# A change to a kernel

A Trainium2 kernel in Tile. Each change is traced through the code before it is run; then its result is given, and at the end why.

## The inputs

From the reference program:

~~~python
D_MODEL = 1024
BATCH = 1
SEQ = 512
DEPTH = 2
CTX_LEN = 256
GRID_W = 64
N_MIXERS = 4
D_FF = 4 * D_MODEL
NORM_EPS = 1e-6
ROPE_THETA = 10000.0
CONV_W = 4
CONV_PAD = (2, 1)
CHUNK = 64
GDN_QK_HEADS = 8
GDN_V_HEADS = 16
GDN_HEAD_DIM = 128
GDN_KEY_DIM = GDN_QK_HEADS * GDN_HEAD_DIM
GDN_VALUE_DIM = GDN_V_HEADS * GDN_HEAD_DIM
GDN_CONV_DIM = 2 * GDN_KEY_DIM + GDN_VALUE_DIM
GDN_IN_DIM = GDN_CONV_DIM + GDN_VALUE_DIM + 4 * GDN_V_HEADS
RET_HEADS = 4
RET_DK = 256
RET_DV = 512
RET_KEY_DIM = RET_HEADS * RET_DK
RET_VALUE_DIM = RET_HEADS * RET_DV
RET_IN_DIM = 2 * RET_KEY_DIM + 2 * RET_VALUE_DIM
LRU_WIDTH = 1280
LRU_BLOCKS = 10
LRU_BLOCK_W = LRU_WIDTH // LRU_BLOCKS
LRU_C = 8.0
SWA_Q_HEADS = 16
SWA_KV_HEADS = 4
SWA_GROUP = SWA_Q_HEADS // SWA_KV_HEADS
SWA_HEAD_DIM = 64
SWA_WINDOW = 128
SWA_BLOCK = 128
SWA_Q_DIM = SWA_Q_HEADS * SWA_HEAD_DIM
SWA_KV_DIM = SWA_KV_HEADS * SWA_HEAD_DIM
SWA_IN_DIM = SWA_Q_DIM + 2 * SWA_KV_DIM
~~~

The reference program's inputs, by name, type and shape:

~~~text
x: float32 [1, 512, 1024]
c: float32 [1, 1024]
ctx: float32 [1, 256, 1024]
c_ctx: float32 [1024]
norm_mix_g: float32 [2, 1024]
norm_ffn_g: float32 [2, 1024]
w_mod: float32 [2, 1024, 6144]
b_mod: float32 [2, 6144]
w_ff1: float32 [2, 1024, 4096]
w_ff2: float32 [2, 4096, 1024]
norm_out_g: float32 [1024]
gdn_w_in: float32 [1, 1024, 6208]
gdn_conv_w: float32 [1, 4, 4096]
gdn_a_log: float32 [1, 2, 16]
gdn_dt_bias: float32 [1, 2, 16]
gdn_norm_g: float32 [1, 128]
gdn_w_out: float32 [1, 2048, 1024]
ret_w_in: float32 [1, 1024, 6144]
ret_decay_logit: float32 [1, 2, 4]
ret_norm_g: float32 [1, 2048]
ret_w_out: float32 [1, 2048, 1024]
lru_w_in: float32 [0, 1024, 2560]
lru_conv_w: float32 [0, 4, 1280]
lru_conv_b: float32 [0, 1280]
lru_w_gate: float32 [0, 2, 10, 128, 256]
lru_b_gate: float32 [0, 2, 10, 256]
lru_lambda: float32 [0, 2, 1280]
lru_w_out: float32 [0, 1280, 1024]
swa_w_in: float32 [0, 1024, 1536]
swa_sink: float32 [0, 16]
swa_w_out: float32 [0, 1024, 1024]
~~~

## The kernel

This version passes the check below. Parts that the changes do not touch are left out, as marked.

~~~python
import math
import itertools
from contextlib import ExitStack
import concourse.bass as bass
import concourse.tile as tile
from concourse import mybir
from concourse.masks import make_identity
from concourse._compat import with_exitstack
F32 = mybir.dt.float32
F32R = mybir.dt.float32r
AF = mybir.ActivationFunctionType
ALU = mybir.AluOpType
PSUM = bass.MemoryType.PSUM
DRAM = bass.MemoryType.DRAM
D = 1024
NC_T = 256
NL_T = 512
T = NC_T + NL_T
NT = T // 128
DFF = 4096
EPS = 1e-6
NCH = 6
CH = 128
NEG = -1.0e30
YD = 1
PRI = 300
PS = 250
P2 = 400
ZN = (6,)
GATE = 6
SC0 = (3, 4)
RG = 2
WP = 200
ORDER0 = ((0,), (1,), (2, 3), (4, 5))
GROUPS = [(0, 1), (3, 4), (2, 5)]
class Trunk:
    def __init__(self, ctx, tc, ins, out, dbg):
        self.ctx, self.tc, self.nc = ctx, tc, tc.nc
        self.i, self.out, self.dbg = ins, out, dbg or {}
    def pool(self, es, name, bufs=1, **kw):
        if kw.get("space") is not DRAM:
            kw.setdefault("reuse_waits", "tile")
        return es.enter_context(self.tc.tile_pool(name=name, bufs=bufs, **kw))
    def split(self, hi, lo, src, scale=None):
        nc = self.nc
        if scale is None:
            nc.scalar.activation(out=hi, in_=src, func=AF.Copy)
            nc.vector.tensor_tensor(out=lo, in0=src, in1=hi.bitcast(F32), op=ALU.subtract)
        else:
            nc.scalar.activation(out=hi, in_=src, func=AF.Copy, scale=scale)
            nc.vector.scalar_tensor_tensor(
                out=lo, in0=src, scalar=scale, in1=hi.bitcast(F32), op0=ALU.mult, op1=ALU.subtract
            )
    def w_cols(self, src, parts=2):
        n = 8 // parts
        res = []
        for h in range(parts):
            raw = self.wraw.tile([128, n, 128], F32, tag="raw", name="raw")
# ... lines 59 to 63 left out
            hl = self.whl.tile([128, 2, n, 128], F32R, tag="hl", name="hl")
# ... lines 65 to 67 left out
    def w_block(self, w, row, col):
        raw = self.wraw.tile([128, 2, 512], F32, tag="raw", name="raw")
        self.nc.sync.dma_start(
            out=raw, in_=w[row:row + 256, col:col + 512].rearrange("(k p) f -> p k f", p=128))
        hl = self.whl.tile([128, 2, 2, 512], F32R, tag="hl", name="hl")
        self.split(hl[:, 0], hl[:, 1], raw)
        return hl
    def gemm_t(self, ps, w, xt, t0, n):
        nc = self.nc
        for k in range(8):
            for i, (a, b) in enumerate(((0, 0), (0, 1), (1, 0))):
                nc.tensor.matmul(
                    ps, lhsT=w(a, k), rhs=xt[:, b, k, t0:t0 + n],
                    start=(k == 0 and i == 0), stop=(k == 7 and i == 2))
    def setup(self):
        nc, ctx = self.nc, self.ctx
        self.const = self.pool(ctx, "const")
        self.dram = self.pool(ctx, "dram", space=DRAM)
        self.ident = self.const.tile([128, 128], F32, name="ident")
        make_identity(nc, self.ident)
        self.ones = self.const.tile([128, 2], F32, name="ones")
        nc.vector.memset(self.ones, 1.0)
        self.mhalf = self.const.tile([128, 1], F32, name="mhalf")
        nc.vector.memset(self.mhalf, -0.5)
        self.onr = self.const.tile([128, 128], F32R, name="onr")
        nc.vector.tensor_copy(self.onr, self.ones[:, 0:1].to_broadcast([128, 128]))
        self.cst = self.const.tile([128, 16], F32, name="cst")
        self.modd = self.dram.tile([2, 2, 6 * D], F32, name="modd")
        self.xd = [self.dram.tile([T, D], F32, name=f"xd{n}") for n in range(2)]
        self.strips = self.dram.tile([4, 128, 896 + 640], F32, name="strips")
        self.xt = self.const.tile([128, 2, 8, T], F32R, name="xt")
    def rsq(self, out, in_):
        self.nc.gpsimd.tensor_tensor(
            out=out, in0=in_, in1=self.mhalf[:in_.shape[0]].to_broadcast(list(in_.shape)), op=ALU.pow
        )
    def mod_start(self, mp, pps, tag):
        nc = self.nc
        crow = mp.tile([16, 128], F32, name="crow")
        nc.sync.dma_start(out=crow[0:8], in_=self.i["c"].rearrange("o (k p) -> (o k) p", p=128))
        nc.sync.dma_start(out=crow[8:16], in_=self.i["c_ctx"].rearrange("(k p) -> k p", p=128))
        cs = mp.tile([40, 128], F32, name="cs")
# ... lines 109 to 111 left out
        ps = pps.tile([128, 40], F32, tag=tag, name="cps")
        nc.tensor.transpose(ps, cs, self.ident[:40, :40])
        nc.vector.tensor_copy(self.cst, ps[:, 0:16])
        col = mp.tile([128, 3, 8], F32, name="col")
# ... lines 116 to 118 left out
    def mod_cols(self, mp, pps, tags, col, xr):
        nc = self.nc
        vec = mp.tile([128, 2, 8, 2], F32, name="vec")
        for q in range(4):
            for ch in (1, 0):
                raw = mp.tile([128, 8, 256], F32, tag="mraw", name="mraw", bufs=4)
                c0 = ch * D + q * 256
                nc.sync.dma_start(
                    out=raw, in_=self.i["w_mod"][0, :, c0:c0 + 256].rearrange("(k p) f -> p k f", p=128))
                pr = pps.tile([2, 256], F32, tag=tags[ch], name="mps")
                for k in range(8):
                    nc.tensor.matmul(pr, lhsT=self.cst[:, k:16:8], rhs=raw[:, k], start=(k == 0), stop=(k == 7))
                row = mp.tile([2, 256], F32, tag="mrow", name="mrow", bufs=2)
                nc.scalar.activation(out=row, in_=pr, func=AF.Copy)
                ps = pps.tile([128, 2, 2], F32, tag="pp", name="mtps")
                for j in range(2):
                    nc.tensor.transpose(ps[:, j], row[:, j * 128:(j + 1) * 128], self.ident[0:2, 0:2])
                for j in range(2):
                    k = 2 * q + j
                    if ch:
                        nc.vector.tensor_scalar(
                            out=vec[:, 1, k], in0=ps[:, j], scalar1=col[:, 1, k:k + 1], scalar2=col[:, 2, k:k + 1],
                            op0=ALU.add, op1=ALU.mult)
                    else:
                        nc.vector.tensor_scalar(
                            out=vec[:, 0, k], in0=ps[:, j], scalar1=col[:, 0, k:k + 1], scalar2=None, op0=ALU.add)
                yield
            if q:
                self.mod_apply(vec, q - 1, xr)
        self.mod_apply(vec, 3, xr)
    def mod_apply(self, vec, q, xr):
        nc = self.nc
        for k in (2 * q, 2 * q + 1):
            hi, lo = self.xt[:, 0, k], xr[:, k]
            for v, t0, n in ((0, NC_T, NL_T), (1, 0, NC_T)):
                sh, sc = vec[:, 0, k, v:v + 1], vec[:, 1, k, v:v + 1]
                nc.scalar.activation(
                    out=hi[:, t0:t0 + n], in_=lo[:, t0:t0 + n], func=AF.Identity, scale=sc, bias=sh)
                nc.vector.tensor_scalar(
                    out=lo[:, t0:t0 + n], in0=lo[:, t0:t0 + n], scalar1=sc, scalar2=sh,
                    op0=ALU.mult, op1=ALU.add)
            nc.vector.tensor_tensor(
                out=self.xt[:, 1, k], in0=lo, in1=hi.bitcast(F32), op=ALU.subtract)
    def mod_part(self, mp, pps, ptag, l, ch, n, n_v, nk, eng=None, rb=1):
        nc = self.nc
        eng = eng or nc.vector
        col = ch * D + n * 256
        accs = [mp.tile([128, 256], F32, tag=f"ma{v}", name=f"ma{v}") for v in range(n_v)]
        for f in range(8 // nk):
            raw = mp.tile([128, nk, 256], F32, tag="mraw", name="mraw", bufs=rb)
            nc.sync.dma_start(
                out=raw,
                in_=self.i["w_mod"][l, f * nk * 128:(f + 1) * nk * 128, col:col + 256].rearrange(
                    "(k p) f -> p k f", p=128))
            for k in range(nk):
                for v in range(n_v):
                    c = self.cst[:, v * 8 + f * nk + k:v * 8 + f * nk + k + 1]
                    if f == 0 and k == 0:
                        eng.tensor_scalar(
                            out=accs[v], in0=raw[:, k], scalar1=c, scalar2=None, op0=ALU.mult)
                    else:
                        eng.scalar_tensor_tensor(
                            out=accs[v], in0=raw[:, k], scalar=c, in1=accs[v], op0=ALU.mult, op1=ALU.add)
        yield
        hls = []
        for v in range(n_v):
            hl = mp.tile([128, 2, 256], F32R, tag=f"mhl{v}", name="mhl")
            with self.after("ACT", "DVE"):
                self.split(hl[:, 0], hl[:, 1], accs[v])
            hls.append(hl)
        yield
        for v in range(n_v):
            hl = hls[v]
            ps = pps.tile([128, 256], F32, tag=ptag, name="mps2")
            with self.after("PE"):
                for a in range(2):
                    nc.tensor.matmul(ps, lhsT=self.onr, rhs=hl[:, a], start=(a == 0), stop=(a == 1))
            m = mp.tile([128, 256], F32, tag=f"ma{v}", name="mb")[0:1]
            nc.sync.dma_start(out=m, in_=self.i["b_mod"][l:l + 1, col:col + 256])
            nc.vector.tensor_tensor(out=m, in0=ps[0:1], in1=m, op=ALU.add)
            nc.sync.dma_start(out=self.modd[l, v:v + 1, col:col + 256], in_=m)
    def mod_rows(self, mp, pps, ptag, l, ch, n):
        nc = self.nc
        col = ch * D + n * 128
        m = mp.tile([2, 128], F32, tag="mrow", name="mrow")
        nc.sync.dma_start(out=m, in_=self.i["b_mod"][l:l + 1, col:col + 128].partition_broadcast(2))
        raw = mp.tile([128, 8, 128], F32, tag="mraw", name="mraw")
        nc.sync.dma_start(out=raw, in_=self.i["w_mod"][l, :, col:col + 128].rearrange("(k p) f -> p k f", p=128))
        yield
        ps = pps.tile([128, 128], F32, tag=ptag, name="mps2")
        with self.after("PE"):
            for k in range(8):
                g = 32 * (k % 4)
                nc.tensor.matmul(
                    ps[g:g + 2], lhsT=self.cst[:, k:k + 9:8], rhs=raw[:, k],
                    start=(k < 4), stop=(k >= 4), tile_position=(0, g))
        for g in range(4):
            nc.vector.tensor_tensor(out=m, in0=ps[32 * g:32 * g + 2], in1=m, op=ALU.add)
        nc.sync.dma_start(out=self.modd[l, :, col:col + 128], in_=m)
    def bcast(self, pool, tag, ap, bufs=None):
        t = pool.tile([128, D], F32, tag=tag, name=tag, **({"bufs": bufs} if bufs else {}))
        self.nc.sync.dma_start(out=t, in_=ap.partition_broadcast(128))
        return t
    def norm_vecs(self, pool, l, g, sh, sc, n_v):
        nc = self.nc
        gb = self.bcast(pool, "gb", g)
        res = []
        for v in range(n_v):
            a = self.bcast(pool, f"nsc{v}", self.modd[l, v, sc * D:(sc + 1) * D])
            nc.vector.scalar_tensor_tensor(out=a, in0=a, scalar=1.0, in1=gb, op0=ALU.add, op1=ALU.mult)
            b = pool.tile([128, 8], F32, tag=f"nsh{v}", name="nsh")
            nc.sync.dma_start(out=b, in_=self.modd[l, v, sh * D:(sh + 1) * D].rearrange("(k p) -> p k", p=128))
            res.append((a, b))
        return res
    def norm_stat(self, pool, x):
        nc = self.nc
        junk = pool.tile([128, D], F32, tag="njunk", name="njunk")
        ms = pool.tile([128, 1], F32, tag="nms", name="nms", bufs=4)
        nc.scalar.activation(out=junk, in_=x, func=AF.Square, accum_out=ms)
        r = pool.tile([128, 1], F32, tag="nr", name="nr", bufs=4)
        nc.vector.tensor_scalar(out=r, in0=ms, scalar1=1.0 / D, scalar2=EPS, op0=ALU.mult, op1=ALU.add)
        self.rsq(r, r)
        return r, junk
    def norm_t(self, pool, pps, ptag, x, vec, t0, r=None):
        nc, xt = self.nc, self.xt
        if r is None:
            r, xn = self.norm_stat(pool, x)
        else:
            xn = pool.tile([128, D], F32, tag="njunk", name="njunk")
        nc.vector.scalar_tensor_tensor(out=xn, in0=x, scalar=r, in1=vec[0], op0=ALU.mult, op1=ALU.mult)
        for half in range(2):
            ps = pps.tile([128, 4, 128], F32, tag=ptag, name="nps")
            for k in range(4):
                nc.tensor.transpose(ps[:, k, :], xn[:, (half * 4 + k) * 128:(half * 4 + k + 1) * 128], self.ident)
            for k in range(4):
                b = vec[1][:, half * 4 + k:half * 4 + k + 1]
                hi, lo = (xt[:, n, half * 4 + k, t0:t0 + 128] for n in range(2))
                nc.scalar.activation(out=hi, in_=ps[:, k], func=AF.Identity, bias=b)
                nc.vector.scalar_tensor_tensor(
                    out=lo, in0=ps[:, k], scalar=b, in1=hi.bitcast(F32), op0=ALU.add, op1=ALU.subtract)
    def src_x(self, t):
        if t < 2:
            return self.i["ctx"][0, t * 128:(t + 1) * 128, :]
        return self.i["x"][0, (t - 2) * 128:(t - 1) * 128, :]
    def layer0_mix(self):
        nc = self.nc
        es_a = ExitStack()
        es_b = ExitStack()
        self.psg = self.pool(es_a, "psg", space=PSUM)
        self.gc = ("gl", 2)
        psk = self.pool(es_a, "psk", space=PSUM)
        self.wraw = self.pool(es_a, "wraw0", bufs=2)
        self.whl = self.pool(es_a, "whl0", bufs=3)
        keep = self.pool(es_a, "keep")
        with ExitStack() as es:
            npool = self.pool(es, "n0", bufs=2)
            mpool = self.pool(es, "m0")
            wpool = self.pool(es, "m1")
            col = self.mod_start(mpool, psk, "kk0")
            raw = mpool.tile([128, 8, T], F32, name="xraw")
            def x_tile(t):
                x = npool.tile([128, D], F32, tag="x0", name="x0", bufs=3)
                nc.sync.dma_start(out=x, in_=self.src_x(t))
                r, xn = self.norm_stat(npool, x)
                nc.vector.tensor_scalar(out=xn, in0=x, scalar1=r, scalar2=None, op0=ALU.mult)
                for half in range(2):
                    ps = psk.tile([128, 4, 128], F32, tag=("uo0", "uo1")[half], name="nps")
                    for k in range(4):
                        nc.tensor.transpose(ps[:, k, :], xn[:, (half * 4 + k) * 128:(half * 4 + k + 1) * 128], self.ident)
                    dst = raw[:, half * 4:half * 4 + 4, t * 128:(t + 1) * 128]
                    if half:
                        nc.scalar.activation(out=dst, in_=ps, func=AF.Copy)
                    else:
                        nc.vector.tensor_copy(dst, ps)
            mods = self.mod_cols(wpool, psk, ("kk0", "kk1"), col, raw)
            for ts in ORDER0:
                next(mods)
                for t in ts:
                    x_tile(t)
            for _ in mods:
                pass
        self.gdn_globals(keep, psk)
        self.gdn_buffers(keep)
        scan = self.pool(es_a, "scan")
        prep = self.pool(es_b, "prep")
        self.yd = self.dram.tile([16, 128, T], F32, name="yd")
        self.zd = self.dram.tile([16, 128, T], F32, name="zd")
        zs = iter(range(16))
        def fill_z():
            h = next(zs, None)
            if h is not None:
                self.z_tile(h, prep)
        st = [{} for _ in range(8)]
        self.mark = {}
        free = ("kk0", "kk1", "uo0", "uo1")
        s1 = [self.gdn_s1(p, st[p], psk, scan, prep) for p in range(8)]
        sv = [self.gdn_sv(p, st[p], prep) for p in range(8)]
        s2 = [self.gdn_s2(p, st[p], psk, scan, prep, free if p == 0 else ("pp",)) for p in range(8)]
        hi = lambda: self.tc.high_priority(PRI)
        for _ in s1[0]:
            pass
        self.gdn_bt(0, st[0], prep)
        n = 0
        while True:
            with hi():
                if next(s2[0], 0) == 0:
                    for _ in self.gdn_iv(0, st[0], psk, prep, free):
                        pass
                    self.gdn_kn(0, st[0], psk, scan)
                    self.gdn_kn(1, st[0], psk, scan)
                    self.gdn_bt(1, st[1], prep)
                    break
            if n == 0:
                fill_z()
            if n in (5, 6):
                next(sv[0])
            elif 7 <= n < 10:
                next(s1[1], None)
            elif n >= 12 and n % 2 == 0 and n < 26:
                fill_z()
            n += 1
        es_l = ExitStack()
        mods = [
            self.mod_rows(prep, psk, "pp", 0, ch, q) for ch in (2, 3, 4) for q in range(8)]
        mods = itertools.chain(*mods)
        ys = []
        for p in range(8):
            g1 = s1[p + 2] if p < 6 else iter(())
            gv = sv[p + 1] if p < 7 else iter(())
            g2 = s2[p + 1] if p < 7 else iter(())
            for n in range(12):
                with hi():
                    self.gdn_step(p, n // 2, n % 2, st[p], psk, scan)
                with self.tc.high_priority(P2):
                    if n == 1:
                        self.gdn_kn(2, st[p], psk, scan)
                    while ys and ys[0][0] <= 12 * p + n:
                        _, q, k = ys.pop(0)
                        self.gdn_y2(q, k, st[q], psk, self.mark["DVE"])
                    for k, last in enumerate((1, 4, 5)):
                        if n == 2 * last + 1:
                            self.gdn_y(p, k, st[p], psk, scan, scan)
                            ys.append((12 * p + n + YD, p, k))
                    for _ in range(4):
                        next(g2, None)
                    if n == GATE and p < 7:
                        for _ in g2:
                            pass
                        for _ in self.gdn_iv(p + 1, st[p + 1], psk, prep, gate=self.mark["ACT"]):
                            pass
                    if n in (9, 10) and p < 7:
                        self.gdn_kn(n - 9, st[p + 1], psk, scan)
                if p < 7:
                    if n in (3, 5):
                        next(gv, None)
                    with self.tc.high_priority(PS):
                        if n in (0, 2, 4):
                            next(g1, None)
                        if n == 6 and p < 6:
                            self.gdn_bt(p + 2, st[p + 2], prep)
                    if n in ZN or (n == 9 and p == 6):
                        fill_z()
                    if n in (3, 6, 9, 11):
                        next(mods, None)
                elif n == 1:
                    es_b.close()
                    prep = self.pool(es_l, "last")
                elif n % 3 == 0:
                    fill_z()
        with hi():
            for _, q, k in ys:
                self.gdn_y2(q, k, st[q], psk, None)
        for _ in range(16):
            fill_z()
        es_l.close()
        self.es_gdn = es_a
    def gemm_pair(self, w):
        pl = self.psg.tile([128, 512], F32, tag="gl", name="gl", bufs=2)
        self.gemm_t(pl, w, self.xt, NC_T, NL_T)
        pc = self.psg.tile([128, 256], F32, tag=self.gc[0], name="gc", bufs=self.gc[1])
        self.gemm_t(pc, w, self.xt, 0, NC_T)
        return ((pl, NC_T, NL_T), (pc, 0, NC_T))
    def z_tile(self, h, prep):
        nc = self.nc
        w = self.w_cols(self.i["gdn_w_in"][0][:, 4096 + h * 128:4096 + (h + 1) * 128])
        zs = prep.tile([128, T], F32, tag="acc", name="zs", bufs=2)
        for ps, t0, n in self.gemm_pair(w):
            nc.scalar.activation(out=zs[:, t0:t0 + n], in_=ps, func=AF.Silu)
        nc.sync.dma_start(out=self.zd[h], in_=zs)
    def gdn_globals(self, keep, psk):
        nc = self.nc
        self.cw = keep.tile([128, 128], F32, name="cw")
        self.ng = keep.tile([128, 1], F32, name="ng")
        nc.sync.dma_start(out=self.ng, in_=self.i["gdn_norm_g"].rearrange("o p -> p o"))
        self.gs = keep.tile([128, 4, 16, NCH], F32, name="gs")
        self.eg = keep.tile([128, 2, 16, NCH], F32, name="eg")
        self.egl = keep.tile([128, 2, 16, NCH], F32, name="egl")
        self.gt = keep.tile([128, 2, 16, NCH], F32, name="gt")
        self.mask = keep.tile([128, 2, CH], F32, name="mask")
        self.gd = self.dram.tile([2, 16, T], F32, name="gd")
        gld = self.dram.tile([2, 16, NCH], F32, name="gld")
        with ExitStack() as es:
            gp = self.pool(es, "gp")
            cwr = gp.tile([128, 128], F32, name="cwr")
            nc.sync.dma_start(out=cwr, in_=self.i["gdn_conv_w"][0].rearrange("w (t p) -> (w t) p", p=128))
            ps = psk.tile([128, 128], F32, tag="pp", name="cwps")
            nc.tensor.transpose(ps, cwr, self.ident)
            nc.vector.tensor_copy(self.cw, ps)
            nc.vector.memset(self.mask, 0.0)
            m = self.mask
            nc.gpsimd.affine_select(
                out=m[:, 0, :], in_=m[:, 0, :], pattern=[[1, CH]], compare_op=ALU.is_ge, fill=NEG,
                base=0, channel_multiplier=-1,
            )
            nc.gpsimd.affine_select(
                out=m[:, 1, :], in_=m[:, 1, :], pattern=[[-1, CH]], compare_op=ALU.is_ge, fill=NEG,
                base=0, channel_multiplier=1,
            )
            def load_ab(raw, k0, n):
                nc.vector.memset(raw, 0.0)
                for d in range(2):
                    for ab in range(2):
                        c0 = 6144 + d * 32 + ab * 16
                        o0 = ab * 64 + d * 32
                        nc.sync.dma_start(
                            out=raw[:, :, o0:o0 + 16],
                            in_=self.i["gdn_w_in"][0, k0 * 128:(k0 + n) * 128, c0:c0 + 16].rearrange(
                                "(k p) f -> p k f", p=128))
            segs = self.gemm_pair(self.w_cols(load_ab))
            dtb = gp.tile([64, 1], F32, name="dtb")
            na = gp.tile([64, 1], F32, name="na")
            nc.vector.memset(dtb, 0.0)
            nc.vector.memset(na, 0.0)
            for d in range(2):
                nc.sync.dma_start(
                    out=dtb[d * 32:d * 32 + 16], in_=self.i["gdn_dt_bias"][0, d:d + 1].rearrange("o p -> p o"))
                nc.sync.dma_start(
                    out=na[d * 32:d * 32 + 16], in_=self.i["gdn_a_log"][0, d:d + 1].rearrange("o p -> p o"))
            nc.scalar.activation(out=na, in_=na, func=AF.Exp)
            nc.vector.tensor_scalar_mul(na, na, -1.0)
            gb = gp.tile([128, T], F32, name="gb")
            xa = gp.tile([64, T], F32, name="xa")
            for ps, t0, n in segs:
                nc.scalar.activation(out=gb[64:128, t0:t0 + n], in_=ps[64:128], func=AF.Sigmoid)
                nc.vector.tensor_scalar(
                    out=xa[:, t0:t0 + n], in0=ps[0:64], scalar1=dtb, scalar2=None, op0=ALU.add)
            e = gp.tile([64, T], F32, name="e")
            nc.scalar.activation(out=e, in_=xa, func=AF.Abs)
            nc.scalar.activation(out=e, in_=e, func=AF.Exp, scale=-1.0)
            nc.vector.tensor_scalar_add(e, e, 1.0)
            nc.scalar.activation(out=e, in_=e, func=AF.Ln)
            nc.vector.scalar_tensor_tensor(out=xa, in0=xa, scalar=0.0, in1=e, op0=ALU.max, op1=ALU.add)
            nc.vector.tensor_scalar(out=xa, in0=xa, scalar1=na, scalar2=None, op0=ALU.mult)
            cm = gp.tile([64, T], F32, name="cm")
            nc.vector.memset(cm, 1.0)
            nc.vector.memset(cm[0:32, 0:T:CH], 0.0)
            nc.vector.memset(cm[32:64, CH - 1:T:CH], 0.0)
            nc.vector.tensor_tensor_scan(
                out=gb[0:32], data0=cm[0:32], data1=xa[0:32], initial=0.0, op0=ALU.mult, op1=ALU.add)
            nc.vector.tensor_tensor_scan(
                out=gb[32:64, ::-1], data0=cm[32:64, ::-1], data1=xa[32:64, ::-1], initial=0.0,
                op0=ALU.mult, op1=ALU.add)
            for d in range(2):
                nc.sync.dma_start(out=self.gd[d], in_=gb[d * 32:d * 32 + 16])
            gl = gp.tile([64, NCH], F32, name="gl")
            nc.vector.tensor_copy(gl[0:32], gb[0:32, CH - 1:T:CH])
            nc.vector.tensor_copy(gl[32:64], gb[32:64, 0:T:CH])
            for d in range(2):
                nc.sync.dma_start(out=gld[d], in_=gl[d * 32:d * 32 + 16])
            glb = gp.tile([128, 2, 16, NCH], F32, name="glb")
            nc.sync.dma_start(out=glb, in_=gld.partition_broadcast(128))
            nc.scalar.activation(out=self.gt, in_=glb, func=AF.Exp)
            for tg in range(2):
                ps = psk.tile([128, 3, 128], F32, tag="pp", name="gtps")
                for t in range(3):
                    nc.tensor.transpose(
                        ps[:, t, :], gb[:, (tg * 3 + t) * 128:(tg * 3 + t + 1) * 128], self.ident)
                for q in range(4):
                    nc.vector.tensor_scalar_mul(
                        self.gs[:, q, :, tg * 3:tg * 3 + 3].rearrange("p r t -> p t r"),
                        ps[:, :, q * 32:q * 32 + 16], 1.0 if q < 2 else -1.0)
            nc.vector.tensor_tensor(out=self.egl, in0=glb, in1=self.gs[:, 0:2], op=ALU.subtract)
            nc.scalar.activation(out=self.egl, in_=self.egl, func=AF.Exp)
            nc.scalar.activation(out=self.eg, in_=self.gs[:, 0:2], func=AF.Exp)
    def gdn_buffers(self, keep):
        nc = self.nc
        self.qkd = [[keep.tile([128, 2 * NCH, CH], F32, name=f"qkd{d}{n}") for d in range(2)] for n in range(2)]
        self.tt = [[keep.tile([128, 2 * NCH, CH], F32, name=f"tt{d}{n}") for d in range(2)] for n in range(2)]
        self.v64 = keep.tile([128, 2 * NCH, 64], F32, name="v64")
        self.u = keep.tile([128, 1024], F32, name="u")
        for t in self.tt[0] + [self.v64, self.u] + self.tt[1]:
            nc.gpsimd.memset(t, 0.0)
        self.ud = [self.dram.tile([2, 2 * NCH, 4, 32, 32], F32, name=f"ud{n}") for n in range(2)]
        self.vd = [self.dram.tile([2, 2 * NCH, 4, 32, 32], F32, name=f"vd{n}") for n in range(2)]
    def conv_tile(self, prep, tile_i):
        nc = self.nc
        w = self.w_cols(self.i["gdn_w_in"][0][:, tile_i * 128:(tile_i + 1) * 128])
        c = [self.cw[:, j * 32 + tile_i:j * 32 + tile_i + 1] for j in range(4)]
        segs = self.gemm_pair(w)
        acc = prep.tile([128, T], F32, tag="acc", name="acc", bufs=2)
        for ps, t0, n in segs:
            nc.scalar.activation(out=acc[:, t0:t0 + n], in_=ps, func=AF.Copy, scale=c[2])
            for j, a, b in ((0, 2, 0), (1, 1, 0), (3, 0, 1)):
                m = n - max(a, b)
                nc.vector.scalar_tensor_tensor(
                    out=acc[:, t0 + a:t0 + a + m], in0=ps[:, b:b + m], scalar=c[j], in1=acc[:, t0 + a:t0 + a + m],
                    op0=ALU.mult, op1=ALU.add)
        return acc
    def gdn_s1(self, p, st, psk, scan, prep):
        nc = self.nc
        kq = scan.tile([128, NCH, 2 * CH], F32, tag="kq", name="kq", bufs=3)
        st["kq"] = kq
        acc = self.conv_tile(prep, 8 + p).rearrange("p (c i) -> p c i", i=CH)
        nc.scalar.activation(out=kq[:, :, 0:CH], in_=acc, func=AF.Silu)
        yield
        acc = self.conv_tile(prep, p).rearrange("p (c i) -> p c i", i=CH)
        nc.scalar.activation(out=kq[:, :, CH:2 * CH], in_=acc, func=AF.Silu)
        yield
        ps = psk.tile([128, 2, NCH], F32, tag="pp", name="ssps")
        for hf in range(2):
            sq = prep.tile([128, 3, 2, CH], F32, tag="acc", name="sq", bufs=2)
            nc.scalar.activation(
                out=sq.rearrange("p c a i -> p c (a i)"), in_=kq[:, hf * 3:hf * 3 + 3], func=AF.Square)
            for c in range(3):
                for a in range(2):
                    nc.tensor.matmul(
                        ps[:, a, hf * 3 + c:hf * 3 + c + 1], lhsT=sq[:, c, a], rhs=self.ones[:, 0:1],
                        start=True, stop=True)
        ssk = prep.tile([128, NCH], F32, tag="ssk", name="ssk")
        sg = scan.tile([128, NCH], F32, tag="sg", name="sg", bufs=3)
        nc.vector.tensor_scalar_add(ssk, ps[:, 0], EPS)
        nc.vector.tensor_scalar(
            out=sg, in0=ps[:, 1], scalar1=128.0 * EPS, scalar2=EPS + 128.0 * EPS * EPS, op0=ALU.mult, op1=ALU.add)
        rk = prep.tile([128, NCH], F32, tag="rk", name="rk")
        self.rsq(rk, ssk)
        nk = scan.tile([128, NCH], F32, tag="nk", name="nk", bufs=3)
        nc.vector.scalar_tensor_tensor(out=nk, in0=ssk, scalar=-1.0, in1=rk, op0=ALU.mult, op1=ALU.mult)
        nc.gpsimd.tensor_tensor(out=rk, in0=rk, in1=rk, op=ALU.mult)
        w = prep.tile([128, 2, 2, NCH], F32, tag="w", name="w", bufs=2)
        we = scan.tile([128, 2, 2, NCH], F32, tag="we", name="we", bufs=3)
        hs = slice(2 * p, 2 * p + 2)
        for d in range(2):
            nc.gpsimd.tensor_tensor(
                out=w[:, d], in0=self.gs[:, 2 + d, hs], in1=rk.unsqueeze(1).to_broadcast([128, 2, NCH]), op=ALU.mult)
            nc.gpsimd.tensor_tensor(out=we[:, d], in0=w[:, d], in1=self.egl[:, d, hs], op=ALU.mult)
        st.update(sg=sg, nk=nk, we=we, w=w)
    def gdn_sv(self, p, st, prep):
        vt = prep.tile([128, 2, T], F32, tag="vt", name="vt")
        st["vt"] = vt
        for h in range(2):
            acc = self.conv_tile(prep, 16 + 2 * p + h)
            self.nc.scalar.activation(out=vt[:, h], in_=acc, func=AF.Silu)
            yield
    def gdn_bt(self, p, st, prep):
        nc = self.nc
        w = st["w"]
        bt = st["bt"] = []
        shape = [128, 2 * NCH, CH]
        for d in range(2):
            e = prep.tile(shape, F32, tag=f"e{d}", name=f"e{d}")
            for h in range(2):
                nc.sync.dma_start(
                    out=e[:, h * NCH:(h + 1) * NCH].rearrange("p c i -> p (c i)"),
                    in_=self.gd[d, 2 * p + h].partition_broadcast(128))
            g = self.gs[:, d, 2 * p:2 * p + 2].rearrange("p h c -> p (h c)")
            nc.gpsimd.tensor_tensor(out=e, in0=e, in1=g.unsqueeze(2).to_broadcast(shape), op=ALU.subtract)
            nc.gpsimd.tensor_tensor(
                out=e, in0=e, in1=self.mask[:, d].unsqueeze(1).to_broadcast(shape), op=ALU.add)
            nc.scalar.activation(out=e, in_=e, func=AF.Exp)
            wd = w[:, d].rearrange("p h c -> p (h c)")
            nc.gpsimd.tensor_tensor(out=e, in0=e, in1=wd.unsqueeze(2).to_broadcast(shape), op=ALU.mult)
            bt.append(e)
    def gdn_s2(self, p, st, psk, scan, prep, tags=("pp",)):
# ... lines 592 to 595 left out
        for g in range(3):
            ps = psk.tile([128, 2, 2 * CH], F32, tag=tags[g % len(tags)], name="kkps")
# ... lines 598 to 609 left out
        btt = prep.tile([128, 2 * NCH, 32], F32, tag="b32", name="btt", bufs=2)
        gsl = [slice(g * 32, (g + 1) * 32) for g in range(4)]
        off32 = prep.tile([128, 2 * NCH, 32], F32, tag="off32", name="off32")
        off64 = prep.tile([128, 2 * NCH, 64], F32, tag="off64", name="off64")
# ... lines 614 to 635 left out
        for c in range(30, 0, -1):
            n = 31 - c
            tmp = prep.tile([128, 256], F32, tag="tmp", name="tmp")
# ... lines 639 to 646 left out
    def gdn_iv(self, p, st, psk, prep, tags=("pp",), gate=None):
# ... lines 648 to 650 left out
        N = 2 * NCH
# ... lines 652 to 658 left out
        v32 = prep.tile([128, N, 32], F32, tag="b32", name="v32", bufs=2)
        xd = prep.tile([128, N, 32], F32, tag="b32", name="xdg", bufs=2)
# ... lines 661 to 672 left out
        ps = psk.tile([128, N, 32], F32, tag=next(tags), name="ivps")
# ... lines 674 to 677 left out
        pc = prep.tile([128, N, 32], F32, tag="b32", name="pc", bufs=2)
        nc.scalar.activation(out=pc, in_=ps, func=AF.Copy)
        yield
        px = psk.tile([128, N, 32], F32, tag=next(tags), name="ivps3")
# ... lines 682 to 687 left out
        ps = psk.tile([128, N, 32], F32, tag=next(tags), name="ivps2")
# ... lines 689 to 699 left out
        pc2 = prep.tile([128, N, 64], F32, tag="pc2", name="pc2")
        for hf in range(2):
            cs = range(hf * NCH, (hf + 1) * NCH)
            ps = psk.tile([128, NCH, 64], F32, tag=next(tags), name="ivps4")
# ... lines 704 to 713 left out
        for hf in range(2):
            cs = range(hf * NCH, (hf + 1) * NCH)
            ps = psk.tile([128, NCH, 64], F32, tag=next(tags), name="ivps5")
# ... lines 717 to 729 left out
    def gdn_kn(self, k, st, psk, scan):
        nc = self.nc
        kq, vt, nk = st["kq"], st["vt"], st["nk"]
        kn = scan.tile([128, 2, CH], F32, tag=f"kn{k}", name="kn")
        nv = scan.tile([128, 2, 2, 128], F32, tag=f"nv{k}", name="nv")
        ps = psk.tile([128, 2, CH], F32, tag="py", name="knps")
# ... lines 736 to 739 left out
        ps = psk.tile([128, 2, 2, 128], F32, tag="py", name="nvps")
# ... lines 741 to 745 left out
    def gdn_step(self, p, step, d, st, psk, scan):
# ... lines 747 to 751 left out
        if not st["o"].get(c, None):
            for k, grp in enumerate(GROUPS):
                if c in grp:
                    ot = scan.tile([128, 2, 256], F32, tag=f"o{k}", name="o")
# ... lines 756 to 761 left out
        bank = psk.tile([128, 512], F32, tag=f"kk{d}", name=f"kk{d}")
# ... lines 763 to 765 left out
        if s is not None:
            nc.tensor.matmul(bank[:, 0:256], lhsT=kq[:, c, 0:CH], rhs=s, start=True, stop=True)
            nc.tensor.matmul(bank[:, 256:512], lhsT=kq[:, c, CH:2 * CH], rhs=s, start=True, stop=True)
            r = scan.tile([128, 256], F32, tag=f"ru{d}", name="r")
# ... lines 770 to 773 left out
            qs = scan.tile([128, 256], F32, tag=f"un{d}", name="qs") if seen else o
# ... lines 775 to 782 left out
        uo = psk.tile([128, 512], F32, tag=f"uo{d}", name=f"uo{d}")
# ... lines 784 to 786 left out
        if not last:
            und = scan.tile([128, 256], F32, tag=f"ru{d}", name="und")
# ... lines 789 to 791 left out
        un = scan.tile([128, 256], F32, tag=f"un{d}", name="un")
        self.mark["ACT"] = nc.scalar.activation(out=un, in_=uo[:, 0:256], func=AF.Copy).ins
        if not last:
            mm = nc.tensor.matmul(bank[:, 0:256], lhsT=kn, rhs=und, start=True, stop=True)
            self.mark["PE"] = mm.ins
            if s is None:
                s = st["s"][d] = scan.tile([128, 256], F32, tag=f"s{d}", name="s")
# ... lines 799 to 804 left out
        for h in range(2):
            nc.tensor.matmul(
                uo[:, 256 + h * 128:384 + h * 128], lhsT=st["qkd"][d][:, h * NCH + c, :], rhs=un[:, hv[h]],
                start=True, stop=True)
        if not seen and qs is None:
            nc.vector.tensor_copy(o, uo[:, 256:512])
        else:
            nc.vector.tensor_tensor(out=o, in0=uo[:, 256:512], in1=o, op=ALU.add)
    def gdn_y(self, p, k, st, psk, scan, prep):
        nc = self.nc
        o, sg = st["o", k].rearrange("p c (h e) -> p c h e", h=2), st["sg"]
        ms = prep.tile([128, 2, 2], F32, tag="ms", name="ms", bufs=2)
        y = prep.tile([128, 2, 2, CH], F32, tag="y", name="y")
# ... lines 818 to 827 left out
    def gdn_y2(self, p, k, st, psk, gate):
# ... lines 829 to 835 left out
        ps = psk.tile([128, 2, 2, CH], F32, tag="py", name="yps")
# ... lines 837 to 844 left out
    def tail_pools(self, es, whl=5, raw=2):
        self.wraw = self.pool(es, "wraw", bufs=raw)
        self.whl = self.pool(es, "whl", bufs=whl)
    def proj(self, acc, pss, lhs, w, row, tiles, first, done=None, job=lambda: None, gate=None):
        nc = self.nc
        hls = {}
        def one(t, hf):
            ps = pss.tile([128, 512], F32, tag="n", name="pn")
            for k in range(4):
                for n, (a, b) in enumerate(((0, 0), (1, 0), (0, 1))):
                    m = nc.tensor.matmul(
                        ps, lhsT=lhs(a, k, t), rhs=hls[hf][k // 2][:, b, k % 2],
                        start=(k == 0 and n == 0), stop=(k == 3 and n == 2))
            self.mark["PE"] = m.ins
            dst = acc[:, t, hf * 512:(hf + 1) * 512]
            if done is not None:
                pool, vecs = gate
                g = pool.tile([128, 512], F32, tag="gtmp", name="gtmp", bufs=2)
# ... lines 863 to 883 left out
    def residual(self, pool, acc, t, gate, src):
        nc = self.nc
        x = pool.tile([128, D], F32, tag="rx", name="rx", bufs=2)
        nc.sync.dma_start(out=x, in_=src)
        a = acc[:, t]
        nc.vector.tensor_tensor(out=a, in0=a, in1=gate, op=ALU.mult)
        nc.gpsimd.tensor_tensor(out=a, in0=a, in1=x, op=ALU.add)
    def after(self, *engines):
        es = ExitStack()
        for e in engines:
            es.enter_context(self.tc.issue_after(self.mark[e]))
        return es
    def gates(self, rp, l, ch, n_v):
        return [self.bcast(rp, f"gate{v}", self.modd[l, v, ch * D:(ch + 1) * D]) for v in range(n_v)]
    def end_pools(self, es, l, ch, n_v, vec_args):
        rp = self.pool(es, "rp")
        gates = self.gates(rp, l, ch, n_v)
        vecs = self.norm_vecs(rp, *vec_args) if vec_args else None
        return rp, gates, vecs
    def out0(self):
        nc = self.nc
        with ExitStack() as es:
            big = self.pool(es, "o0acc")
            acc = big.tile([128, NT, D], F32, name="o0acc")
# ... lines 908 to 912 left out
            def done(t):
                rp, gates, vecs = end
                nc.sync.dma_start(out=self.xd[0][t * 128:(t + 1) * 128, :], in_=acc[:, t])
                self.norm_t(rp, psn, "t", acc[:, t], vecs[1 if t < 2 else 0], t * 128)
            for g in range(4):
                yhs = []
                for k in range(4):
                    yt = big.tile([128, T], F32, tag="yt", name="yt", bufs=2)
                    zt = big.tile([128, T], F32, tag="zt", name="zt", bufs=2)
# ... lines 922 to 924 left out
                    yh = big.tile([128, 2, T], F32R, tag="yh", name="yh", bufs=5)
# ... lines 926 to 936 left out
    def ffn(self, l, xs, xo):
        nc, xt = self.nc, self.xt
        tiles = [2, 3, 4, 5, 0, 1] if l == 0 else [2, 3, 4, 5]
        with ExitStack() as es:
            big = self.pool(es, f"f{l}big")
            acc = big.tile([128, NT, D], F32, name=f"facc{l}")
# ... lines 943 to 955 left out
            def done(t):
                x = acc[:, t]
                if l == 0:
                    nc.sync.dma_start(out=xo[t * 128:(t + 1) * 128, :], in_=x)
                    self.norm_t(rp, psn, "t", x, vecs[1 if t < 2 else 0], t * 128)
                else:
                    r, _ = self.norm_stat(rp, x)
                    nc.vector.scalar_tensor_tensor(out=x, in0=x, scalar=r, in1=og, op0=ALU.mult, op1=ALU.mult)
                    nc.sync.dma_start(out=self.out[0, (t - 2) * 128:(t - 1) * 128, :], in_=x)
            for b in range(8):
# ... lines 966 to 969 left out
                def square(segs):
                    h = hp.tile([128, 2, T], F32R, tag="h", name="fh", bufs=5)
                    for ps, t0, n in segs:
                        r = hp.tile([128, 512], F32, tag="r", name="fr", bufs=2)[:, 0:n]
                        nc.scalar.activation(out=r, in_=ps, func=AF.Relu)
                        self.mark["ACT"] = nc.scalar.activation(out=h[:, 0, t0:t0 + n], in_=r, func=AF.Square).ins
                        nc.vector.tensor_tensor(out=r, in0=r, in1=r, op=ALU.mult)
                        self.mark["DVE"] = nc.vector.tensor_tensor(
                            out=h[:, 1, t0:t0 + n], in0=r, in1=h[:, 0, t0:t0 + n].bitcast(F32),
                            op=ALU.subtract).ins
                    hs.append(h)
                begun = []
                for f in range(4):
                    c0 = b * 512 + f * 128
                    with self.tc.high_priority(WP) if b == 0 and f < 2 else ExitStack():
                        w = self.w_cols(self.i["w_ff1"][l][:, c0:c0 + 128], 1)
                    if l == 0:
                        square(self.gemm_pair(w))
                    else:
                        pl = psg.tile([128, 512], F32, tag="gl", name="gl", bufs=2)
                        if b == 0 and f < 2:
                            self.gemm_t(pl[:, 0:384], w, xt, NC_T, 384)
                            begun.append((pl, w))
# ... lines 993 to 1003 left out
                if b == 7:
                    for _ in jobs:
                        pass
                if l == 0 and b == 6:
                    gates = self.gates(rp, l, 5, 2)
                    vecs = self.norm_vecs(rp, 1, self.i["norm_mix_g"][1], 0, 1, 2)
# ... lines 1010 to 1026 left out
    def layer1_mix(self, xs, xo):
        nc, xt = self.nc, self.xt
        with ExitStack() as es:
            late = self.pool(es, "rlate")
            acc = late.tile([128, 4, D], F32, name="racc")
            self.ro = [late.tile([128, 512], F32, name=f"ro{n}") for n in range(4)]
# ... lines 1033 to 1036 left out
            gcol = big.tile([128, 16], F32, name="gcol")
            gr = big.tile([16, 128], F32, name="gr")
            nc.sync.dma_start(out=gr, in_=self.i["ret_norm_g"].rearrange("o (t p) -> (o t) p", p=128))
            ps = pss.tile([128, 16], F32, tag="n", name="gps")
# ... lines 1041 to 1045 left out
            cosb = hp.tile([128, 512], F32, name="cosb")
            sinb = hp.tile([128, 512], F32, name="sinb")
# ... lines 1048 to 1051 left out
                def __getitem__(_, ix):
                    return accv[ix[1]][:, ix[2]] if len(ix) == 3 else accv[ix[1]]
            end = {}
            def fin():
                es_q.close()
                rp, gates, vecs = self.end_pools(es_v, 1, 2, 1, (1, self.i["norm_ffn_g"][1], 3, 4, 1))
                for t in (2, 3, 4, 5):
                    self.residual(rp, Acc(), t, gates[0], xs[t * 128:(t + 1) * 128, :])
                def done(t):
                    nc.sync.dma_start(out=xo[t * 128:(t + 1) * 128, :], in_=accv[t])
                    self.norm_t(rp, psg, "g", accv[t], vecs[0], t * 128)
                return done, (rp, gates)
# ... lines 1064 to 1066 left out
    def ret_strips(self, sp):
        nc = self.nc
        strips = self.strips
        lg = sp.tile([128, 8], F32, name="lg")
        e = sp.tile([128, 8], F32, name="lge")
# ... lines 1072 to 1079 left out
        for o0, w in [(n * 224, 224) for n in range(4)] + [(896, 320), (896 + 320, 320)]:
            dl = sp.tile([128, 320], F32, tag="dl", name="dl")[:, 0:w]
            dp = sp.tile([128, 320], F32, tag="dp", name="dp")[:, 0:w]
            dn = sp.tile([128, 320], F32, tag="dn", name="dn")[:, 0:w]
# ... lines 1084 to 1094 left out
            for h in range(4):
                a = sp.tile([128, 320], F32, tag="sa", name="sa", bufs=2)[:, 0:w]
                b = sp.tile([128, 320], F32, tag="sb", name="sb")[:, 0:w]
# ... lines 1098 to 1106 left out
    def ret_qk(self, col, psg, hp, cosb, sinb, tag, with_ctx):
        nc, xt = self.nc, self.xt
        src = self.i["ret_w_in"][0][:, col:col + 256].rearrange("(k p) (b a f) -> a b p k f", p=128, b=2, a=2)
        out = hp.tile([128, 2, 2, T if with_ctx else 512], F32R, tag=tag, name=tag)
        l0 = NC_T if with_ctx else 0
        pl = []
        for a in range(2):
            def load(raw, k0, n):
                for b in range(2):
                    nc.sync.dma_start(out=raw[:, :, b * 64:(b + 1) * 64], in_=src[a, b])
            with self.tc.high_priority(WP) if col == 0 else ExitStack():
                w = self.w_cols(load, 1)
            p = psg.tile([128, 512], F32, tag="g", name="rl")
            self.gemm_t(p, w, xt, NC_T, NL_T)
            pl.append(p)
            if with_ctx:
                q = psg.tile([128, 512], F32, tag="g", name="rc")
                self.gemm_t(q[:, 0:NC_T], w, xt, 0, NC_T)
                self.split(out[:, 0, a, 0:NC_T], out[:, 1, a, 0:NC_T], q[:, 0:NC_T])
        for a in range(2):
            m = hp.tile([128, 512], F32, tag="t2", name="rm", bufs=4)
            m2 = hp.tile([128, 512], F32, tag="t2", name="rm2", bufs=4)
# ... lines 1129 to 1133 left out
    def ret_head(self, h, psg, pss, vp, hp, cosb, sinb, gcol, acc, fin):
        nc, xt = self.nc, self.xt
        w = self.i["ret_w_in"][0]
        st = hp.tile([128, 1536], F32, tag="st", name="st")
# ... lines 1138 to 1140 left out
        v = vp.tile([128, 2, 6, 512], F32R, tag="rv", name="rv")
        hls = [self.w_block(w, n * 256, 2048 + h * 512) for n in range(4)]
        def nat(ps, t):
            for kk in range(8):
                for n, (a, b) in enumerate(((0, 0), (1, 0), (0, 1))):
                    nc.tensor.matmul(
                        ps, lhsT=xt[:, a, kk, t * 128:(t + 1) * 128], rhs=hls[kk // 2][:, b, kk % 2],
                        start=(kk == 0 and n == 0), stop=(kk == 7 and n == 2))
        def score(jt):
            ps = psg.tile([128, 512], F32, tag="g", name="sc")
            for a in range(2):
                for n, (i, j) in enumerate(((0, 0), (0, 1), (1, 0))):
                    nc.tensor.matmul(
                        ps, lhsT=k[:, i, a, jt * 128:(jt + 1) * 128], rhs=q[:, j, a, :],
                        start=(a == 0 and n == 0), stop=(a == 1 and n == 2))
            o0 = 896 + 128 - jt * 128 if jt < 2 else 384 - (jt - 2) * 128
            pf = hp.tile([128, 512], F32, tag="t2", name="pf", bufs=4)
            nc.vector.tensor_tensor(out=pf, in0=ps, in1=st[:, o0:o0 + 512], op=ALU.mult)
            pt = hp.tile([128, 2, 512], F32R, tag="pt", name="pt", bufs=2)
# ... lines 1160 to 1162 left out
        for t in range(NT):
            ps = pss.tile([128, 512], F32, tag="n", name="rvp")
# ... lines 1165 to 1168 left out
        pvs = [pss.tile([128, 512], F32, tag="n", name="pv") for _ in range(4)]
        for jt in range(NT):
            for it in range(4):
                for n, (i, j) in enumerate(((0, 0), (0, 1), (1, 0))):
                    nc.tensor.matmul(
                        pvs[it], lhsT=pts[jt][:, i, it * 128:(it + 1) * 128], rhs=v[:, j, jt],
                        start=(jt == 0 and n == 0), stop=(jt == 5 and n == 2))
            if len(pts) < NT:
                score(len(pts))
        os_ = []
        for it in range(4):
            o = self.ro[it]
            st6 = vp.tile([128, 6], F32, tag="st6", name="st6", bufs=2)
            mv = vp.tile([128, 2], F32, tag="mv", name="mv", bufs=2)
            nc.vector.bn_stats(out=st6, in_=pvs[it])
            nc.vector.bn_aggr(out=mv, in_=st6)
            r = vp.tile([128, 1], F32, tag="rr", name="rr", bufs=2)
# ... lines 1186 to 1192 left out
        yt = vp.tile([128, 2, 4, 512], F32R, tag="rv", name="ryt")
        for it in range(4):
            ps = (psg if it < RG else pss).tile([128, 512], F32, tag="g" if it < RG else "n", name="rgp")
            nat(ps, it + 2)
            g = vp.tile([128, 512], F32, tag="rgs", name="rgs")
            nc.scalar.activation(out=g, in_=ps, func=AF.Silu)
            nc.vector.tensor_tensor(out=os_[it], in0=os_[it], in1=g, op=ALU.mult)
            ps = psg.tile([128, 4, 128], F32, tag="g", name="rtp")
# ... lines 1201 to 1209 left out
    def run(self):
        self.setup()
        self.layer0_mix()
        self.es_gdn.close()
        self.out0()
        self.ffn(0, self.xd[0], self.xd[1])
        self.layer1_mix(self.xd[1], self.xd[0])
        self.ffn(1, self.xd[0], None)
@with_exitstack
def trunk_kernel(ctx, tc, *aps):
    names = _INS + ["rope_cos", "rope_sin"]
    Trunk(ctx, tc, dict(zip(names, aps[:-1])), aps[-1], None).run()
_INS = [
# ... lines 1223 to 1226 left out
def _rope_tables():
    import numpy as np
    t = np.arange(NL_T)
    nf = 64
    inv = (10000.0 ** (-np.arange(nf, dtype=np.float32) / np.float32(nf))).astype(np.float32)
    row = (t // 64).astype(np.float32)
    col = (t % 64).astype(np.float32)
    ang = np.concatenate([inv[:, None] * row[None], inv[:, None] * col[None]], axis=0).astype(np.float32)
    return np.cos(ang).astype(np.float32), np.sin(ang).astype(np.float32)
def kernel(**inputs):
# ... lines 1237 to 1244 left out
    for n, a in host.items():
        arrays[f"in_{n}"] = a
        aps.append(nc.dram_tensor(f"in_{n}", a.shape, mybir.dt.from_np(a.dtype), kind="ExternalInput").ap())
    out = nc.dram_tensor("out_0", (1, NL_T, D), F32, kind="ExternalOutput").ap()
# ... lines 1249 to 1253 left out
~~~

## The check

Each version is built for the chip and then run in the instruction-level simulator with its race detector on. The run must end, and the outputs must be finite and agree with the reference within bounds. A version can fail by a data race, a semaphore race, a deadlock, NaN or inf, wrong values, a read of memory that it has not written, or a refusal by the build. The simulator fills memory that was never written with NaN and refuses most reads of bytes that still belong to an earlier tile. Tile gives a tile its slot at its first write; tiles of one tag take their slots in the order in which the code first writes them, while other ready work may be reordered; a deadlock over slots is found when the kernel is built.

## Change 1, to the kernel above

~~~diff
--- before.py
+++ after.py
@@ -339,7 +339,7 @@
             n += 1
         es_l = ExitStack()
         mods = [
-            self.mod_rows(prep, psk, "pp", 0, ch, q) for ch in (2, 3, 4) for q in range(8)]
+            self.mod_rows(prep, psk, "py", 0, ch, q) for ch in (2, 3, 4) for q in range(8)]
         mods = itertools.chain(*mods)
         ys = []
         for p in range(8):
@@ -378,7 +378,7 @@
                             self.gdn_bt(p + 2, st[p + 2], prep)
                     if n in ZN or (n == 9 and p == 6):
                         fill_z()
-                    if n in (3, 6, 9, 11):
+                    if n in (4, 5, 6) or n == 3 and p < 4:
                         next(mods, None)
                 elif n == 1:
                     es_b.close()
~~~

### Trace

1. The diff has two hunks.
   - Hunk 1: the 24 `mod_rows` generators get `ptag` "py" instead of "pp". This moves their PSUM tile `ps` [128,128] F32 from the one-slot "pp" bank to the one-slot "py" bank of `psk`.
   - Hunk 2: `next(mods, None)` runs at `n in (4, 5, 6) or n == 3 and p < 4` instead of `n in (3, 6, 9, 11)`, still under `p < 7`. It touches the number and timing of calls, the `prep` tags mraw and mrow, and the writes to `modd`.

2. Do the fewer calls still finish all 24 generators? Each has one `yield`, and `itertools.chain` runs them in turn. Call 1 runs generator 1 to its yield. Call 2 resumes it to its end and runs generator 2 to its yield. Call k ends generator k-1, so 24 need 25 calls. By precedence the condition is `(n in (4,5,6)) or (n == 3 and p < 4)`. That gives 4 calls for each of p = 0..3 (16) and 3 for each of p = 4, 5, 6 (9), so 25 in all. Call 25 falls at p=6, n=6, ends generator 24 and returns None. The old schedule made 28 calls, the last three idle. Every slice of `modd[0, :, 2*D:5*D]` is therefore written: ch 2, 3 and 4, each with q 0..7 of 128 columns. The count has no slack, but it is exact.

3. Does any generator touch `prep` after it closes? `es_b.close()` runs at p=7, n=1. The last use by `mod_rows` is p=6, n=6: the DVE adds and the DMA of `m` to `modd`. The generators received `prep` as an argument when the list was built, and that pool is still open at p=6. A tile of the new "last" pool that takes the bytes of those tiles waits for all their accessors, the outgoing DMA included. The order is kept.

4. Is the mark present when first needed? Call 1 at p=0, n=3 stops at the yield before `with self.after("PE")`. Call 2 at p=0, n=4 reads `self.mark["PE"]`. It is set by `self.mark["PE"] = mm.ins` in `gdn_step` under `if not last`. The lines that compute `last` are left out of `gdn_step`, but `gdn_step(0, 0, ...)` is the first of six steps per direction and n=0..4 have run by then. The old schedule also resumed inside p=0, at n=6, only two calls later. The key exists on the printed evidence.

5. Does "py" fit? `psk` has tags kk0, kk1, uo0, uo1, pp and py at one bank each, and `psg` has "gl" with 2, which makes 8 banks. The largest "py" tile is `[128, 2, 2, 128]` F32, 2048 bytes; the moved tile needs 512. No bank is added.

6. Can the one "py" slot deadlock? A cycle needs a "py" tile whose last accessor is written after the first write of the next "py" tile. The users are `gdn_kn` (knps, then nvps), `gdn_y2` (yps) and now `mod_rows` (mps2). `gdn_kn` and `gdn_y2` are called plainly, not stepped, so no other user enters in the middle. Part of their bodies is left out. `mod_rows` allocates `ps` after its only yield, and its 8 matmuls and 4 DVE adds follow without another yield. All lifetimes in "py" are therefore nested in code order.

7. Can `issue_after` point forward? At p=0, n=4 the matmuls wait for the mark of a step already traced; at p=3, n=3 and p=6, n=6 likewise. `gdn_y2` is gated on the current `self.mark["DVE"]`, also earlier. A high-priority `gdn_y2` may be held behind a low-priority mps2, but that tile needs only earlier instructions: a delay, no cycle. "pp" merely loses users.

8. Do consecutive calls at n=4, 5, 6 overwrite mraw or mrow? Each has one slot. Generator k reads `raw` and sends `m` out before generator k+1 loads them. The new DMA waits for the tile's release, so only time is lost.

9. Are the accumulations right in the new bank? k=0..3 have `start` and land at partitions 0, 32, 64 and 96; k=4..7 add to the same ones. The Trainium skill's PSUM page says that the first matmul clears bits per bank and 32-partition quadrant, so the four groups are independent and old "py" bits do no harm. The adds read only `ps[32 * g:32 * g + 2]`, all written. DVE reads against PE writes of the next "py" tile are ordered by the slot release.

10. Who reads `modd`? `out0` and later read ch 2, 3 and 4 after the loop, through a tracked DRAM tile, and all slices are written per step 2.

11. Forecast: no fault followed from any step. The riskiest new access is mps2 in the shared "py" bank, closed by its unbroken lifetime after the `yield`. The exact 25 calls close the other risk. A pass is expected.

Verdict before the run: it passes the check (chance of passing: 91 in 100).

### Result

The version passed the check. It also gave the right result on a Trainium2 chip.

## Why change 1 passed

A near version produced NaN or inf:

~~~text
NonfiniteError: modd_72 has 49152 nan elements, 37.5%
~~~

From that version to this one:

~~~diff
--- before.py
+++ after.py
@@ -379,5 +379,5 @@
                     if n in ZN or (n == 9 and p == 6):
                         fill_z()
-                    if n in (4, 5, 6) or n == 3 and p == 0:
+                    if n in (4, 5, 6) or n == 3 and p < 4:
                         next(mods, None)
                 elif n == 1:
~~~

The weakest place is the number of `next(mods, None)` calls. Each `mod_rows` generator has one `yield`, so call k ends generator k-1, and the 24 generators need 25 calls.

The line `if n in (4, 5, 6) or n == 3 and p < 4:` gives four calls for p = 0 to 3 and three for p = 4 to 6: 16 + 9 = 25. The last call, at p = 6 and n = 6, ends generator 24 before `es_b.close()`.

The near version has `n == 3 and p == 0`, so 4 + 18 = 22 calls. Generators 1 to 21 finish, 22 stops at its `yield`, and 23 and 24 never begin. By `for ch in (2, 3, 4) for q in range(8)` the missing ones are ch 4 with q 5, 6 and 7, or 3 × 128 = 384 columns of `modd` in both rows.

The message counts 49152 elements, 37.5%. That is 128 × 384 of a 128 × 1024 read, the shape that `bcast` makes of one 1024-column slice; the reading call is likely `norm_vecs` under `out0`, whose lines are partly left out.

The rule comes from the code and the check: the simulator fills never-written memory with NaN, and only the 25th call completes the writes.

The trace in hindsight. Step 2 decided it: the recount gives 25 calls needed and 25 made, "no slack, but it is exact", and the near version, three calls short, lost exactly three 128-column slices. Step 6 rested on the left-out parts of `gdn_kn` and `gdn_y2`, and step 10 on the left-out reads in `out0`. The pass shows that the build found no slot deadlock on "py", and that the PE mark existed at its first use. The near message supports step 10 in that an unwritten part of `modd` is really read. The chip run gave the right result as well, so the four-quadrant accumulation of step 9 in the moved bank has been run on hardware too.

To carry over. When a change alters how often chained generators are advanced, count the calls over the whole loop against the calls needed, one more than the number of generators when each has a single yield, and name the slices that the last ones write.
